# Reworked start of the expert phase: slot selection read straight from the PSUM counts, first gather split by rows, and scratch columns re-laid

A Trainium2 kernel in raw Bass, reviewed for correctness before it was run.

## The reference

~~~python
import jax, jax.numpy as jnp
from jax import lax
import numpy as np
D_MODEL = 1024
BATCH = 1
SEQ = 256
DEPTH = 1
CHUNK = 64
N_MEM = 256
EPS = 1e-6
ROPE_THETA = 10000.0
RET_HEADS = 4
RET_DK = 64
RET_DV = 128
SWA_HEADS = 4
SWA_KV_HEADS = 2
SWA_DH = 64
SWA_WINDOW = 128
SWA_WIN_CHUNKS = SWA_WINDOW // CHUNK
MEM_HEADS = 4
MEM_DH = 64
N_EXPERTS = 32
TOP_K = 4
D_EXPERT = D_MODEL
SWIGLU_LIMIT = 7.0
SWIGLU_ALPHA = 1.702
MOE_BLOCK = 256
RET_QK_W = RET_HEADS * RET_DK
RET_V_W = RET_HEADS * RET_DV
SWA_Q_W = SWA_HEADS * SWA_DH
SWA_KV_W = SWA_KV_HEADS * SWA_DH
MEM_Q_W = MEM_HEADS * MEM_DH
MEM_KV_W = 2 * MEM_HEADS * MEM_DH
MIX_WIDTH = RET_V_W + SWA_Q_W + MEM_Q_W
IN_SPLITS = (RET_QK_W, RET_QK_W, RET_V_W, RET_V_W, SWA_Q_W, SWA_KV_W, SWA_KV_W, MEM_Q_W)
IN_WIDTH = RET_QK_W * 2 + RET_V_W * 2 + SWA_Q_W + SWA_KV_W * 2 + MEM_Q_W
kernel_name = "hybrid_retention_swa_memory_moe_block"
def rms_norm(x, g):
    xf = x.astype(jnp.float32)
    y = xf * lax.rsqrt(jnp.mean(xf * xf, axis=-1, keepdims=True) + EPS)
    return (y * g.astype(jnp.float32)).astype(x.dtype)
def rope_tables(positions, dim):
    inv = ROPE_THETA ** (-jnp.arange(0, dim, 2, dtype=jnp.float32) / dim)
    ang = positions.astype(jnp.float32)[..., None] * inv
    return jnp.cos(ang), jnp.sin(ang)
def apply_rope(x, cos, sin):
    x1, x2 = jnp.split(x.astype(jnp.float32), 2, axis=-1)
    c = cos[:, :, None, :]
    s = sin[:, :, None, :]
    return jnp.concatenate([x1 * c - x2 * s, x2 * c + x1 * s], axis=-1).astype(x.dtype)
def retention(q, k, v, g, positions):
    B, S = q.shape[0], q.shape[1]
    nc = S // CHUNK
    f32 = jnp.float32
    cos, sin = rope_tables(positions, RET_DK)
    q = apply_rope(q, cos, sin).astype(f32)
    k = apply_rope(k, cos, sin).astype(f32) * (RET_DK ** -0.5)
    log_gamma = jnp.log1p(-(2.0 ** (-5.0 - jnp.arange(RET_HEADS, dtype=f32))))
    idx = jnp.arange(CHUNK, dtype=f32)
    intra = jnp.exp(log_gamma[:, None, None] * jnp.abs(idx[:, None] - idx[None, :]))
    q_dec = jnp.exp(log_gamma[:, None] * (idx + 1.0)[None, :]).T
    k_dec = jnp.exp(log_gamma[:, None] * (CHUNK - 1.0 - idx)[None, :]).T
    chunk_dec = jnp.exp(log_gamma * CHUNK)
    qc = q.reshape(B, nc, CHUNK, RET_HEADS, RET_DK)
    kc = k.reshape(B, nc, CHUNK, RET_HEADS, RET_DK)
    vc = v.astype(f32).reshape(B, nc, CHUNK, RET_HEADS, RET_DV)
    scores = jnp.einsum('bnihd,bnjhd->bnhij', qc, kc) * intra
    o_intra = jnp.einsum('bnhij,bnjhe->bnihe', scores, vc)
    kv = jnp.einsum('bnjhd,bnjhe->bnhde', kc * k_dec[None, None, :, :, None], vc)
    def step(state, kv_n):
        return state * chunk_dec[None, :, None, None] + kv_n, state
    _, prev = lax.scan(step, jnp.zeros((B, RET_HEADS, RET_DK, RET_DV), f32), jnp.moveaxis(kv, 1, 0))
    prev = jnp.moveaxis(prev, 0, 1)
    o_inter = jnp.einsum('bnihd,bnhde->bnihe', qc * q_dec[None, None, :, :, None], prev)
    o = (o_intra + o_inter).reshape(B, S, RET_HEADS, RET_DV)
    o = o * lax.rsqrt(jnp.mean(o * o, axis=-1, keepdims=True) + EPS)
    o = jax.nn.silu(g.astype(f32)) * o
    return o.reshape(B, S, RET_V_W).astype(v.dtype)
def sliding_window_attention(q, k, v, q_gain, k_gain, sinks, positions):
    B, S = q.shape[0], q.shape[1]
    nc = S // CHUNK
    grp = SWA_HEADS // SWA_KV_HEADS
    f32 = jnp.float32
    cos, sin = rope_tables(positions, SWA_DH)
    q = apply_rope(rms_norm(q, q_gain), cos, sin)
    k = apply_rope(rms_norm(k, k_gain), cos, sin)
    qc = q.astype(f32).reshape(B, nc, CHUNK, SWA_KV_HEADS, grp, SWA_DH)
    kc = k.astype(f32).reshape(B, nc, CHUNK, SWA_KV_HEADS, SWA_DH)
    vc = v.astype(f32).reshape(B, nc, CHUNK, SWA_KV_HEADS, SWA_DH)
    pad = SWA_WIN_CHUNKS - 1
    pw = ((0, 0), (pad, 0), (0, 0), (0, 0), (0, 0))
    kp = jnp.pad(kc, pw)
    vp = jnp.pad(vc, pw)
    kb = jnp.concatenate([kp[:, w:w + nc] for w in range(SWA_WIN_CHUNKS)], axis=2)
    vb = jnp.concatenate([vp[:, w:w + nc] for w in range(SWA_WIN_CHUNKS)], axis=2)
    logits = jnp.einsum('bnihgd,bnjhd->bnhgij', qc, kb) * (SWA_DH ** -0.5)
    key_chunk = (jnp.arange(nc)[:, None] - pad
                 + (jnp.arange(SWA_WIN_CHUNKS * CHUNK) // CHUNK)[None, :])
    valid = key_chunk >= 0
    logits = jnp.where(valid[None, :, None, None, None, :], logits, -jnp.inf)
    sink = sinks.astype(f32).reshape(SWA_KV_HEADS, grp)[None, None, :, :, None, None]
    m = jnp.maximum(jnp.max(logits, axis=-1, keepdims=True), sink)
    p = jnp.exp(logits - m)
    attn = p / (jnp.sum(p, axis=-1, keepdims=True) + jnp.exp(sink - m))
    o = jnp.einsum('bnhgij,bnjhd->bnihgd', attn, vb)
    return o.reshape(B, S, SWA_Q_W).astype(v.dtype)
def memory_attention(q, mk, mv, q_gain, k_gain):
    B, S = q.shape[0], q.shape[1]
    f32 = jnp.float32
    qn = rms_norm(q, q_gain).astype(f32)
    kn = rms_norm(mk, k_gain).astype(f32)
    logits = jnp.einsum('bshd,bmhd->bhsm', qn, kn) * (MEM_DH ** -0.5)
    attn = jax.nn.softmax(logits, axis=-1)
    o = jnp.einsum('bhsm,bmhd->bshd', attn, mv.astype(f32))
    return o.reshape(B, S, MEM_Q_W).astype(mv.dtype)
def moe_ffn(h, w_router, b_router, w_up, b_up, w_down, b_down):
    B, S, D = h.shape
    T = B * S
    TK = T * TOP_K
    ht = h.reshape(T, D)
    logits = (ht @ w_router + b_router).astype(jnp.float32)
    top_val, top_idx = lax.top_k(logits, TOP_K)
    gates = jax.nn.softmax(top_val, axis=-1)
    flat_e = top_idx.reshape(TK).astype(jnp.int32)
    flat_t = jnp.arange(TK, dtype=jnp.int32) // TOP_K
    flat_g = gates.reshape(TK)
    order = jnp.argsort(flat_e)
    se = flat_e[order]
    counts = jnp.zeros((N_EXPERTS,), jnp.int32).at[flat_e].add(1)
    starts = jnp.cumsum(counts) - counts
    padded = ((counts + MOE_BLOCK - 1) // MOE_BLOCK) * MOE_BLOCK
    pad_ends = jnp.cumsum(padded)
    pad_starts = pad_ends - padded
    dest = pad_starts[se] + (jnp.arange(TK, dtype=jnp.int32) - starts[se])
    n_rows = ((TK + MOE_BLOCK - 1) // MOE_BLOCK) * MOE_BLOCK + N_EXPERTS * MOE_BLOCK
    n_blocks = n_rows // MOE_BLOCK
    row_tok = jnp.full((n_rows,), T, jnp.int32).at[dest].set(flat_t[order])
    row_gate = jnp.zeros((n_rows,), jnp.float32).at[dest].set(flat_g[order])
    block_e = jnp.minimum(
        jnp.searchsorted(pad_ends, jnp.arange(n_blocks, dtype=jnp.int32) * MOE_BLOCK, side='right'),
        N_EXPERTS - 1).astype(jnp.int32)
    h_pad = jnp.concatenate([ht, jnp.zeros((1, D), ht.dtype)], axis=0)
    def expert_block(args):
        e, tok, gate = args
        xb = h_pad[tok]
        hu = xb @ w_up[e] + b_up[e]
        x_glu, x_lin = jnp.split(hu, 2, axis=-1)
        x_glu = jnp.minimum(x_glu, SWIGLU_LIMIT)
        x_lin = jnp.clip(x_lin, -SWIGLU_LIMIT, SWIGLU_LIMIT)
        act = x_glu * jax.nn.sigmoid(SWIGLU_ALPHA * x_glu) * (x_lin + 1.0)
        y = act @ w_down[e] + b_down[e]
        return y * gate[:, None].astype(y.dtype)
    y = lax.map(expert_block, (block_e, row_tok.reshape(n_blocks, MOE_BLOCK),
                               row_gate.reshape(n_blocks, MOE_BLOCK)))
    out = jax.ops.segment_sum(y.reshape(n_rows, D), row_tok, num_segments=T + 1)[:T]
    return out.reshape(B, S, D).astype(h.dtype)
def setup_inputs(seed: int = 0) -> dict:
    key = jax.random.key(seed)
    ks = jax.random.split(key, 24)
    f32 = jnp.float32
    nrm = lambda k, shape, s: jax.random.normal(k, shape, f32) * s
    gain = lambda k, shape: 1.0 + 0.02 * jax.random.normal(k, shape, f32)
    x = jax.random.normal(ks[0], (BATCH, SEQ, D_MODEL), f32)
    mem = jax.random.normal(ks[1], (BATCH, N_MEM, D_MODEL), f32)
    offsets = jax.random.randint(ks[2], (BATCH, 1), 0, 64, dtype=jnp.int32) * CHUNK
    positions = (offsets + jnp.arange(SEQ, dtype=jnp.int32)[None, :]).astype(jnp.int32)
    return {
        "x": x,
        "mem": mem,
        "positions": positions,
        "g_mix": gain(ks[3], (DEPTH, D_MODEL)),
        "g_mem": gain(ks[4], (DEPTH, D_MODEL)),
        "w_in": nrm(ks[5], (DEPTH, D_MODEL, IN_WIDTH), D_MODEL ** -0.5),
        "w_mem_kv": nrm(ks[6], (DEPTH, D_MODEL, MEM_KV_W), D_MODEL ** -0.5),
        "swa_q_gain": gain(ks[7], (DEPTH, SWA_DH)),
        "swa_k_gain": gain(ks[8], (DEPTH, SWA_DH)),
        "swa_sinks": nrm(ks[9], (DEPTH, SWA_HEADS), 0.5),
        "mem_q_gain": gain(ks[10], (DEPTH, MEM_DH)),
        "mem_k_gain": gain(ks[11], (DEPTH, MEM_DH)),
        "w_out": nrm(ks[12], (DEPTH, MIX_WIDTH, D_MODEL), MIX_WIDTH ** -0.5),
        "g_ffn": gain(ks[13], (DEPTH, D_MODEL)),
        "w_router": nrm(ks[14], (DEPTH, D_MODEL, N_EXPERTS), D_MODEL ** -0.5),
        "b_router": nrm(ks[15], (DEPTH, N_EXPERTS), 0.01),
        "w_up": nrm(ks[16], (DEPTH, N_EXPERTS, D_MODEL, 2 * D_EXPERT), D_MODEL ** -0.5),
        "b_up": nrm(ks[17], (DEPTH, N_EXPERTS, 2 * D_EXPERT), 0.01),
        "w_down": nrm(ks[18], (DEPTH, N_EXPERTS, D_EXPERT, D_MODEL), D_EXPERT ** -0.5),
        "b_down": nrm(ks[19], (DEPTH, N_EXPERTS, D_MODEL), 0.01),
    }
def reference(x, mem, positions, g_mix, g_mem, w_in, w_mem_kv, swa_q_gain, swa_k_gain, swa_sinks,
              mem_q_gain, mem_k_gain, w_out, g_ffn, w_router, b_router, w_up, b_up, w_down, b_down):
    B, S = x.shape[0], x.shape[1]
    split_at = []
    acc = 0
    for w in IN_SPLITS[:-1]:
        acc += w
        split_at.append(acc)
    for l in range(DEPTH):
        h = rms_norm(x, g_mix[l])
        proj = h @ w_in[l]
        rq, rk, rv, rg, sq, sk, sv, mq = jnp.split(proj, split_at, axis=-1)
        mkv = rms_norm(mem, g_mem[l]) @ w_mem_kv[l]
        mk, mv = jnp.split(mkv, 2, axis=-1)
        n_mem = mem.shape[1]
        o_ret = retention(rq.reshape(B, S, RET_HEADS, RET_DK), rk.reshape(B, S, RET_HEADS, RET_DK),
                          rv.reshape(B, S, RET_HEADS, RET_DV), rg.reshape(B, S, RET_HEADS, RET_DV),
                          positions)
        o_swa = sliding_window_attention(sq.reshape(B, S, SWA_HEADS, SWA_DH),
                                         sk.reshape(B, S, SWA_KV_HEADS, SWA_DH),
                                         sv.reshape(B, S, SWA_KV_HEADS, SWA_DH),
                                         swa_q_gain[l], swa_k_gain[l], swa_sinks[l], positions)
        o_mem = memory_attention(mq.reshape(B, S, MEM_HEADS, MEM_DH),
                                 mk.reshape(B, n_mem, MEM_HEADS, MEM_DH),
                                 mv.reshape(B, n_mem, MEM_HEADS, MEM_DH),
                                 mem_q_gain[l], mem_k_gain[l])
        x = x + jnp.concatenate([o_ret, o_swa, o_mem], axis=-1) @ w_out[l]
        x = x + moe_ffn(rms_norm(x, g_ffn[l]), w_router[l], b_router[l], w_up[l], b_up[l],
                        w_down[l], b_down[l])
    return x
_drawn_inputs = setup_inputs
def setup_inputs(seed=0):
    import zlib
    import numpy as np
    out = dict(_drawn_inputs(seed))
    spreads = {}
    factors = {'g_mem': 7.977,
     'swa_q_gain': 19.191,
     'swa_k_gain': 27.685,
     'swa_sinks': 8.0,
     'mem_q_gain': 6.196,
     'mem_k_gain': 5.577,
     'b_up': 36.727,
     'b_down': 42.49,
     'g_ffn': 4.505,
     'b_router': 7.242}
    for name, (base, spread) in spreads.items():
        noise = np.random.default_rng([zlib.crc32(name.encode()), seed]).standard_normal(out[name].shape)
        drawn = base * np.exp(spread * noise) if base else spread * noise
        out[name] = __import__('jax').numpy.asarray(drawn.astype(out[name].dtype))
    for name, factor in factors.items():
        out[name] = (out[name] * factor).astype(out[name].dtype)
    return out
~~~

## The kernel before

This version passed the check below.

Parts that the change does not touch are left out, as marked.

~~~python
from contextlib import ExitStack
import numpy as np
import concourse.bass as bass
from concourse import mybir
P = 128
CHUNK = 64
EPS = 1e-6
ROPE_THETA = 10000.0
RET_HEADS, RET_DV = 4, 128
SWA_HEADS, SWA_KV_HEADS = 4, 2
MEM_HEADS = 4
DH = 64
TOP_K = 4
LIMIT = 7.0
ALPHA = 1.702
SCALE = DH ** -0.5
MASKED = -1e30
FAR = 1e9
GONE = 3.0e38
SLOTS = 64
RING = 12
SLOT_COLS = 4096
# ... lines 23 to 25 left out
ALU = mybir.AluOpType
ACT = mybir.ActivationFunctionType
AX_X = mybir.AxisListType.X
TWO_PI_HI = 6.28125
TWO_PI_MID = float(np.float32(np.round((2 * np.pi - TWO_PI_HI) * 2.0 ** 20) / 2.0 ** 20))
TWO_PI_LO = float(np.float32(2 * np.pi - TWO_PI_HI - TWO_PI_MID))
ROUND = 12582912.0
PI = float(np.float32(np.pi)) - 2.0 ** -22
CONST_WIDTHS = {"ident": P, "iota": SLOTS, "half": 2, "row": 18, "before": P, "inv": DH // 2, "band": 6, "dist": 3 * P}
CONST_AT = {}
CONST_COLS = 0
# ... lines 37 to 39 left out
KEPT_CONSTS, EARLY_CONSTS, NARROW_CONSTS = CONST_AT["row"][1], CONST_AT["before"][1], CONST_AT["band"][1]
ROW_WIDTHS = {"swa_q": DH, "swa_k": DH, "mem_q": DH, "mem_k": DH, "sinks": SWA_HEADS, "b_router": 32}
ROW_AT = {}
ROW_COLS = 0
# ... lines 44 to 46 left out
GAIN_ROWS = ROW_AT["sinks"][0]
# ... lines 48 to 72 left out
def layer_kernel(nc, x, mem, x_turned, mem_turned, positions, w_mq, w_in, w_mem_kv, small_params, w_out_rows, w_router, w_moe, b_up,
                 b_down, constants, out):
    _, S, D = x.shape
    E = w_router.shape[2]
    F = b_up.shape[2] // 2
    TILES = S // P
    KD = D // P
    KF = F // P
    PAIRS = E // 2
    BLOCKS = S // SLOTS
    N = 512
    MQ_BANKS = RV_BANKS = RET_O_BANKS = (2, 7)
    MIXED_BANKS = (0, 1, 3, 4)
    HEAD_BANKS = (5, 6, 0, 1)
    RET_BANKS = (2, 7, 3, 4)
    H2_BANKS, H2_LAST = (2, 7, 5, 6), 3
    ROUTE_BANKS, COUNT_BANKS = (2, 5), (2, 4)
    FIRST_GATHER_BANKS, GATHER_BANKS = (1, 3, 4, 4), (3, 1)
    DOWN_BANKS, TURN_BANKS, BACK_BANK = (0, 2), (0, 1), 2
    RESULT_BANKS = (4, 5, 6, 7)
    assert (S, D, F, E) == (256, 1024, 1024, P // 4) and mem.shape[1] == S
    MIX_CHUNKS = 8
    UP_CHUNKS = KD
    DOWN_CHUNKS = KF // 2
    PAIR_CHUNKS = UP_CHUNKS + DOWN_CHUNKS
    TWOS = PAIR_CHUNKS // 2
    assert RING == PAIR_CHUNKS
    FIRST_ORDER = (0, 1, 4, 5, 2, 3, 6, 7, 8, 9, 10, 11)
    SECOND_PIECES = {0: (3, 4), **{j: (0, 4, 8) for j in range(1, 6)}, 9: (3, 8)}
    THIRD_PIECES = (0, 3, 4, 8)
    LATE_SLOT = 10
    MOVED, MOVED_SLOT, MOVED_BANKS = 3 * 512, 9, (6, 7, 5)
    LATE_PIECES = ((2048, 4096), (0, 1024), (1024, 2048))
    TWO_LOADS = [int(sum(1 + (len(LATE_PIECES) - 1 if j == LATE_SLOT else j == LATE_SLOT + 1) + (len(SECOND_PIECES[j]) - 1 if j in SECOND_PIECES else 1)
                         for j in (2 * d, 2 * d + 1))) + (d in (0, MOVED_SLOT // 2)) for d in range(TWOS)]
    BDOWN_PAIR = 8
    WIDE = (4, 12)
    FIRST_PIECES = (0, 1, 2, 4, KD)
    GAIN_COLS = 3 * KD
    FILLING = 8
    with ExitStack() as ctx:
        def sb(name, shape, dt=F32):
            return ctx.enter_context(nc.sbuf_tensor(name, shape, dt))
        def sem(name):
            return ctx.enter_context(nc.semaphore(name))
        psum = ctx.enter_context(nc.psum_tensor("psum", [P, 8, N], F32))
# ... lines 119 to 121 left out
        at = [RING * SLOT_COLS]
        def carve(cols):
            at[0] += cols
            assert at[0] < everything.shape[1]
# ... lines 126 to 149 left out
        expert_start = at[0]
        XT_cols, early_half, sig = carve(KD * P), carve(KF * P + D), carve(N)
        actT_cols, Y = early_half[:, 0:KF * P], early_half[:, KF * P:]
        XT, actT = (a.rearrange("p (k s) -> p k s", k=KD) for a in (XT_cols, actT_cols))
        glu, lin = Y[:, 0:N], Y[:, N:2 * N]
        def borrowed(buffer, *widths):
            at, parts = 0, []
            for n in widths:
                parts.append(buffer[:, at:at + n])
                at += n
            assert at <= buffer.shape[1]
            return parts
        angle, cos2, sin2, cosr, sinr, pos_f = borrowed(XT_cols, 4 * TILES * (DH // 2), *[TILES * DH] * 4, TILES)
        angle = angle.rearrange("p (a t n) -> p a t n", a=4, t=TILES)
        cos2, sin2, cosr, sinr = (tiles(a) for a in (cos2, sin2, cosr, sinr))
        pos_i = pos_f.bitcast(I32)
        wr, = borrowed(back_cols, KD * E)
        gain_rows, = borrowed(actT_cols, GAIN_ROWS)
        router, narrow_const, late_rows = borrowed(sig, TILES * E * 5 + SLOTS, NARROW_CONSTS - EARLY_CONSTS, ROW_COLS - GAIN_ROWS)
        wr = wr.rearrange("p (k e) -> p k e", k=KD)
        logits, chosen, spared, powers, spots = (tiles(router[:, i * TILES * E:(i + 1) * TILES * E]) for i in range(5))
        iota_one = router[:, TILES * E * 5:]
        ones, before = borrowed(sel_and_gated[:, TILES * P:], P, P)
        small, = borrowed(gatesT_cols, 256)
        dist, = borrowed(Y, CONST_COLS - NARROW_CONSTS)
        swa_gain, = borrowed(sig, 6 * DH)
        swa_gain = swa_gain.rearrange("p (h d) -> p h d", h=6)
        w_mq_sb, mem_sb = taken(0, KD * 256, TILES * D)
        w_mq_sb = w_mq_sb.rearrange("p (k n) -> p k n", k=KD)
        mem_sb = mem_sb.rearrange("p (t d) -> p t d", t=TILES)
        w_group = [everything[:, n * SLOT_COLS:(n + 1) * SLOT_COLS] for n in (1, 2, 3, 9)]
        w_mem = everything[:, 10 * SLOT_COLS:11 * SLOT_COLS]
        memT_cols, mv, decay = taken(5, KD * S, 512, RET_HEADS * 3 * P)
        rv, retP_cols, rqk, rkT = taken(6, 1024, RET_HEADS * 3 * P, 1024, 512)
# ... lines 184 to 208 left out
        used = [0]
        def cols(n):
            used[0] += n
            assert used[0] <= small.shape[1]
            return small[:, used[0] - n:used[0]]
        ss_mem, rs_mem = cols(TILES), cols(TILES)
        ss_x, rs_x = cols(TILES), cols(TILES)
        ss_mk, rs_mk = cols(8), cols(8)
        ss_mq, rs_mq = cols(8), cols(8)
        ss_s, rs_s = cols(12), cols(12)
        ss_ret, rs_ret = cols(8), cols(8)
        ss_half = cols(5)
        mem_max, mem_neg, mem_sum, mem_inv = cols(8), cols(8), cols(8), cols(8)
        swa_max, swa_neg, swa_sum, swa_sink, swa_inv = cols(8), cols(8), cols(8), cols(8), cols(8)
        minus_half = cols(16)
        posf = cols(TILES)
        top_v = cols(32).rearrange("p (t j) -> p t j", t=TILES)
        top_neg, top_sum, top_inv = cols(TILES), cols(TILES), cols(TILES)
        top_g = cols(8).rearrange("p (t j) -> p t j", t=TILES)
        count_f = cols(1)
        def constant(name):
            lo, hi = CONST_AT[name]
            return const[:, lo:hi] if hi <= KEPT_CONSTS else narrow_const[:, lo - EARLY_CONSTS:hi - EARLY_CONSTS]
        def parameter(name):
            lo, hi = ROW_AT[name]
            return gain_rows[:, lo:hi] if hi <= GAIN_ROWS else late_rows[:, lo - GAIN_ROWS:hi - GAIN_ROWS]
        ident = constant("ident")
        ones_ready = sem("ones_ready")
        const_in, x_in, mem_in = (
            sem("const_in"), [sem("x_in0"), sem("x_in1")], [sem("mem_in0"), sem("mem_in1")])
        params_in, router_in = sem("params_in"), sem("router_in")
        xT_in, memT_in = [sem(f"xT_in{i}") for i in range(len(FIRST_PIECES) - 1)], sem("memT_in")
        swa_w_in = [sem(f"swa_w_in{i}") for i in range(len(FIRST_PIECES) - 1)]
        expert_biases_in, out_written = sem("expert_biases_in"), sem("out_written")
        w_mq_in, w_mem_in = sem("w_mq_in"), sem("w_mem_in")
# ... lines 244 to 275 left out
        RET_READ, MEM_READ, SWA_READ = TILES, TILES + 1, TILES + 2
        cat_mem, cat_swa, ret_gated, ret_turned, cat_ret = (
            sem("cat_mem"), sem("cat_swa"), sem("ret_gated"), sem("ret_turned"), sem("cat_ret"))
        x2_half, h2_half, h2T_half, xt_first = sem("x2_half"), sem("h2_half"), sem("h2T_half"), sem("xt_first")
        mixed, x2_ready = sem("mixed"), sem("x2_ready")
        h2_turned, h2T_ready, routed, top_ready, top_exp = (
            sem("h2_turned"), sem("h2T_ready"), sem("routed"), sem("top_ready"), sem("top_exp"))
        chosen_ready, gates_ready, placed, count_ready = (
            sem("chosen_ready"), sem("gates_ready"), sem("placed"), sem("count_ready"))
        gates_turned, counted = sem("gates_turned"), sem("counted")
        sel_first = sem("sel_first")
        sel_ready, gated_ready, whose_ready = sem("sel_ready"), sem("gated_ready"), sem("whose_ready")
        biased, gathered, xt_ready = sem("biased"), sem("gathered"), sem("xt_ready")
        gathered_two = sem("gathered_two")
        moved = sem("moved")
        glu_ready, lin1_ready = sem("glu_ready"), sem("lin1_ready")
        sig_ready, act_ready = sem("sig_ready"), sem("act_ready")
        up_done = sem("up_done")
        up_read = sem("up_read")
        gatesT_ready, bdown_used = sem("gatesT_ready"), sem("bdown_used")
        gated_turned, back_ready = sem("gated_turned"), sem("back_ready")
        act_turned, actT_ready = sem("act_turned"), sem("actT_ready")
        y_half = sem("y_half")
        down_half, y_ready, combined, y_added = sem("down_half"), sem("y_ready"), sem("combined"), sem("y_added")
        def pair_used(q):
            return q * PAIR_CHUNKS + (MIX_CHUNKS + PAIR_CHUNKS)
# ... lines 302 to 316 left out
        def _(sp):
# ... lines 318 to 322 left out
            for t in range(TILES):
                sp.dma_start(xy[:, t], x[0, t * P:(t + 1) * P, :]).then_inc(x_in[t], 16)
            sp.dma_start(pos_i, positions).then_inc(const_in, 16)
            sp.dma_start(gain_rows, small_params[:, 0:GAIN_ROWS]).then_inc(params_in, 16)
            sp.dma_start(late_rows, small_params[:, GAIN_ROWS:]).then_inc(params_in, 16)
            sp.dma_start(slots[0][:, 0:2048], w_mq).then_inc(w_mq_in, 16)
            sp.dma_start(memT_cols, mem_turned.rearrange("p k n -> p (k n)")).then_inc(memT_in, 16)
# ... lines 330 to 332 left out
            sp.dma_start(const, constants[:, 0:KEPT_CONSTS]).then_inc(const_in, 16)
            sp.dma_start(before, constants[:, KEPT_CONSTS:EARLY_CONSTS]).then_inc(const_in, 16)
            sp.dma_start(narrow_const, constants[:, EARLY_CONSTS:NARROW_CONSTS]).then_inc(const_in, 16)
            sp.dma_start(dist, constants[:, NARROW_CONSTS:]).then_inc(const_in, 16)
            for n in range(3):
                sp.dma_start(w_group[n], w_in[n]).then_inc(w_group_in[n], 16)
# ... lines 339 to 376 left out
            for half in range(2):
# ... lines 378 to 380 left out
                sp.dma_start(slots[11][:, part], chunk(11)[:, part]).then_inc(two_in[5], 16)
            sp.wait_ge(moved, len(MOVED_BANKS))
            sp.dma_start(slots[MOVED_SLOT][:, 0:MOVED], chunk(PAIR_CHUNKS)[:, 0:MOVED]).then_inc(two_in[0], 16)
            def wait_used(q, j):
# ... lines 385 to 388 left out
            def second_pair():
# ... lines 390 to 402 left out
                for c0, c1 in zip(THIRD_PIECES, THIRD_PIECES[1:]):
# ... lines 404 to 412 left out
                    sp.dma_start(slots[0][:, part], chunk(2 * PAIR_CHUNKS)[:, part]
                                 ).then_inc(two_in[0] if c0 else second_half_in, 16)
            def pair(q, p, single=0, begun=(0, 0, 0)):
                for d in range(TWOS):
                    if d < single:
                        for i, done in enumerate((two_in[d], odd_in[d])):
                            if i >= begun[d]:
                                wait_used(q, 2 * d + i)
                                sp.dma_start(slots[2 * d + i], chunk(q * PAIR_CHUNKS + 2 * d + i)).then_inc(done, 16)
                    else:
                        wait_used(q, 2 * d + 1)
# ... lines 424 to 433 left out
            def pair_before_last():
                q = PAIRS - 2
                for i, done in enumerate((two_in[0], odd_in[0])):
                    wait_used(q, i)
                    sp.dma_start(slots[i], chunk(q * PAIR_CHUNKS + i)).then_inc(done, 16)
                for d in range(1, TWOS - 2):
                    wait_used(q, 2 * d + 1)
                    sp.dma_start(two_slots[d], two_of_pair(q, d)).then_inc(two_in[d], 16)
                    credit(d)
                for j, done in zip(range(UP_CHUNKS, PAIR_CHUNKS), (two_in[4], odd_in[4], two_in[5], quarters_in[0])):
                    wait_used(q, j)
                    sp.dma_start(slots[j], chunk(q * PAIR_CHUNKS + j)).then_inc(done, 16)
                for arrived in (tenth_half_in, *quarters_in[1:]):
                    sp.sem_inc(arrived, 16)
            def last_pair():
                q = PAIRS - 1
                for j in range(UP_CHUNKS):
                    wait_used(q, j)
                    done = (odd_in if j % 2 else two_in)[j // 2]
                    sp.dma_start(slots[j], chunk(q * PAIR_CHUNKS + j)).then_inc(done, 16)
                for n in range(2):
                    for i in range(DOWN_CHUNKS):
# ... lines 456 to 460 left out
                        for k, done in enumerate(arrived):
                            first = n * SLOT_COLS // 2 + k * size
                            part = slice(first, first + size)
                            sp.dma_start(slots[j][:, part], chunk(q * PAIR_CHUNKS + j)[:, part]).then_inc(done, 16)
            def store_result():
                for n in range(2):
# ... lines 467 to 485 left out
        def _(pool):
# ... lines 487 to 492 left out
            step(nc.gpsimd.memset(minus_half, -0.5))
            def root(name, summed, done, ss, rs, width):
                n = ss.shape[1]
                pool.wait_ge(summed, done)
                step(nc.gpsimd.tensor_scalar(ss, ss, 1.0 / width, EPS, ALU.mult, ALU.add))
                nc.gpsimd.tensor_tensor(rs, ss, minus_half[:, 0:n], ALU.pow).then_inc(rstd[name], 1)
# ... lines 499 to 508 left out
            for t in range(TILES):
                last = 2 + t
                if t == 1:
                    pool.wait_ge(squares["ffn"], 4)
                    step(nc.gpsimd.tensor_tensor(ss_half[:, 1:2], ss_half[:, 1:2], ss_half[:, 3:4], ALU.add))
                    last = 4
                pool.wait_ge(squares["ffn"], last + 1)
                step(nc.gpsimd.tensor_tensor(ss_half[:, t:t + 1], ss_half[:, t:t + 1], ss_half[:, last:last + 1], ALU.add))
                nc.gpsimd.tensor_tensor(rs_ffn[:, t:t + 1], ss_half[:, t:t + 1], minus_half[:, 0:1], ALU.pow
                                        ).then_inc(rstd["ffn"], 1)
        @block.scalar
        def _(act):
# ... lines 521 to 639 left out
            act.wait_ge(routed, TILES)
            act.wait_ge(chosen_ready, TILES)
            for i, b in enumerate(MOVED_BANKS):
                nc.scalar.activation(psum[:, b], slots[MOVED_SLOT][:, i * N:(i + 1) * N], ACT.Copy).then_inc(moved, 1)
            act.wait_ge(moved, len(MOVED_BANKS))
            act.wait_ge(slot_used, MIX_CHUNKS + 1)
            for i, b in enumerate(MOVED_BANKS):
# ... lines 647 to 650 left out
            def pair(q, bdown=False):
                for i in range(2):
                    act.wait_ge(glu_ready, 2 * q + (i + 1))
                    nc.scalar.activation(sig, glu, ACT.Sigmoid, scale=ALPHA).then_inc(sig_ready, 1)
                    if i == 0:
                        act.wait_ge(gated_turned, q + 1)
# ... lines 657 to 685 left out
        def _(dve):
            V = nc.vector
            count = [0]
            def step(ins):
                count[0] += 1
                ins.then_inc(dve_step, 1)
                dve.wait_ge(dve_step, count[0])
            def turned_gain(dst, src, gain0, k0, kn, n):
                g = norm_gain[:, gain0 + k0:gain0 + k0 + kn].unsqueeze(2).to_broadcast([P, kn, n])
                return V.tensor_tensor(dst, src.rearrange("p (k n) -> p k n", k=kn), g, ALU.mult)
            for i, k in enumerate(reversed(range(KD))):
                if i in FIRST_PIECES:
                    dve.wait_ge(xT_in[FIRST_PIECES.index(i)], 16)
                V.tensor_scalar(hT[:, k], hT[:, k], norm_gain[:, k:k + 1], None, ALU.mult).then_inc(hT_ready, 1)
            dve.wait_ge(const_in, 16 * 5)
            step(V.tensor_copy(posf, pos_i))
# ... lines 702 to 722 left out
            for t in range(TILES):
                V.tensor_scalar(cosr[:, t], cos2[:, t], rs_x[:, t:t + 1], None, ALU.mult)
                last = V.tensor_scalar(sinr[:, t], sin2[:, t], rs_x[:, t:t + 1], None, ALU.mult)
            last.then_inc(rotation_ready, 1)
            def heads(a, n):
                return a.rearrange("p (h d) -> p h d", h=n)
            def per_head(a, n, width=DH):
                return a.unsqueeze(2).to_broadcast([P, n, width])
            def over_heads(a, n):
                return a.unsqueeze(1).to_broadcast([P, n, a.shape[1]])
            def head_sums(name, src, ss, done, n):
                dve.wait_ge(squares[name], done)
                V.tensor_reduce(ss, heads(src, n), AX_X, ALU.add).then_inc(sums[name], 1)
            def normed(dst, src, rs, row_rs, n):
                step(V.tensor_scalar(rs, rs, row_rs, None, ALU.mult))
# ... lines 738 to 828 left out
            def add_mixed(c):
# ... lines 830 to 832 left out
                for lo, hi, ready in parts:
                    part = xy[:, t, n * N + lo:n * N + hi]
                    V.tensor_tensor(part, psum[:, MIXED_BANKS[c], lo:hi], part, ALU.add).then_inc(ready, 1)
            def take_h2(c):
                i, t = c // 2, c % 2
                if c == 3:
# ... lines 839 to 841 left out
                    dve.wait_ge(h2_turned, c + 1)
                    turned_gain(hT[:, 6:8, t * P:(t + 1) * P], psum[:, H2_LAST, 0:2 * P], 2 * KD, 6, 2, P
                                ).then_inc(h2T_ready, 1)
                    return
                dve.wait_ge(h2_turned, c + 1)
                turned_gain(hT[:, 4 * i:4 * i + 4, t * P:(t + 1) * P], psum[:, H2_BANKS[c]], 2 * KD, 4 * i, 4, P
                            ).then_inc(h2T_ready, 1)
            def choose(t):
                dve.wait_ge(routed, t + 1)
                dve.wait_ge(rstd["ffn"], t + 1)
                step(V.scalar_tensor_tensor(out=logits[:, t], in0=psum[:, ROUTE_BANKS[t], 0:E], scalar=rs_ffn[:, t:t + 1],
                                            in1=parameter("b_router"), op0=ALU.mult, op1=ALU.add))
                step(V.max(top_v[:, t, 0:8], logits[:, t]))
                step(V.match_replace(spared[:, t], top_v[:, t].rearrange("p (a b) -> p a b", b=8)[:, :, 0:TOP_K],
                                     logits[:, t], -GONE))
                V.tensor_scalar(chosen[:, t], spared[:, t], -GONE, None, ALU.is_equal).then_inc(chosen_ready, 1)
                V.tensor_scalar(top_neg[:, t:t + 1], top_v[:, t, 0:1], -1.0, None, ALU.mult).then_inc(top_ready, 1)
            def weigh(t):
                dve.wait_ge(top_exp, t + 1)
                step(V.reciprocal(top_inv[:, t:t + 1], top_sum[:, t:t + 1]))
                V.scalar_tensor_tensor(out=gates[:, t], in0=powers[:, t], scalar=top_inv[:, t:t + 1], in1=chosen[:, t],
                                       op0=ALU.mult, op1=ALU.mult).then_inc(gates_ready, 1)
            def build_whose(p):
                V.tensor_scalar(whose.rearrange("p (e s) -> p e s", e=2),
                                constant("half").unsqueeze(2).to_broadcast([P, 2, SLOTS]), constant("row")[:, bass.ds(p, 1)], None,
                                ALU.is_equal).then_inc(whose_ready, 1)
            def place_and_select(t):
                dve.wait_ge(placed, t + 1)
                step(V.scalar_tensor_tensor(out=spots[:, t], in0=psum[:, COUNT_BANKS[t], 64:64 + E], scalar=1.0,
                                            in1=chosen[:, t], op0=ALU.add, op1=ALU.mult))
                for e in range(2):
                    last = V.tensor_scalar(sel[:, t, e * SLOTS:(e + 1) * SLOTS], iota_one, spots[:, t, e:e + 1],
                                           rs_ffn[:, t:t + 1], ALU.is_equal, ALU.mult)
                last.then_inc((sel_first, sel_ready)[t], 1)
            V.memset(top_v[:, :, 8:8 + TOP_K], GONE)
            V.tensor_scalar(iota_one, constant("iota"), 1.0, None, ALU.add)
            build_whose(0)
            add_mixed(0)
            add_mixed(1)
            take_h2(0)
            take_h2(1)
            add_mixed(2)
            take_h2(2)
            choose(0)
            place_and_select(0)
            add_mixed(3)
            take_h2(3)
            weigh(0)
# ... lines 890 to 892 left out
            def build_sel(q):
                for t in range(TILES):
                    for e in range(2):
                        last = V.tensor_scalar(sel[:, t, e * SLOTS:(e + 1) * SLOTS], constant("iota"),
                                               place[:, t, bass.ds(2 * q + e, 1)], rs_ffn[:, t:t + 1],
                                               ALU.is_equal, ALU.mult)
                last.then_inc(sel_ready, 1)
            def build_gated(q, p):
                for t in range(TILES):
                    for e in range(2):
                        last = V.tensor_scalar(gated[:, t, e * SLOTS:(e + 1) * SLOTS], constant("iota"),
                                               place[:, t, bass.ds(2 * q + e, 1)], gates[:, t, bass.ds(2 * p + e, 1)],
                                               ALU.is_equal, ALU.mult)
                last.then_inc(gated_ready, 1)
            def take_gathered(q, i, banks=GATHER_BANKS):
                dve.wait_ge(gathered, 2 * q + (i + 1))
                turned_gain(XT[:, 4 * i:4 * i + 4], psum[:, banks[i]], 2 * KD, 4 * i, 4, P).then_inc(xt_ready, 1)
            for b in range(BLOCKS):
                last = V.tensor_scalar(place[:, :, b * E:(b + 1) * E], spots, -1.0 - b * SLOTS, None, ALU.add)
            step(last)
            weigh(1)
            dve.wait_ge(gathered_two, 1)
            turned_gain(XT[:, 0:2], psum[:, FIRST_GATHER_BANKS[0], 0:2 * P], 2 * KD, 0, 2, P).then_inc(xt_first, 1)
            dve.wait_ge(gathered, 1)
            turned_gain(XT[:, 2:4], psum[:, FIRST_GATHER_BANKS[1], 2 * P:4 * P], 2 * KD, 2, 2, P).then_inc(xt_ready, 1)
            dve.wait_ge(counted, 1)
            step(V.tensor_reduce(count_f, psum[:, 4, 256:256 + E], AX_X, ALU.max))
            V.tensor_copy(count_i, count_f[0:1]).then_inc(count_ready, 1)
            take_gathered(0, 1, FIRST_GATHER_BANKS[2:])
            def pair(q, p, first=False):
                if not first:
                    for i in range(2):
                        take_gathered(q, i)
                build_sel(q + 1)
                if not first:
                    dve.wait_ge(back_ready, q)
                build_gated(q, p)
                for i in range(2):
                    dve.wait_ge(up_done, 4 * q + (2 * i + 1))
                    V.tensor_scalar(glu, psum[:, i], LIMIT, None, ALU.min).then_inc(glu_ready, 1)
                    dve.wait_ge(up_done, 4 * q + (2 * i + 2))
                    V.tensor_scalar(lin, psum[:, 2 + i], LIMIT, -LIMIT, ALU.min, ALU.max).then_inc(up_read, 1)
                    dve.wait_ge(up_read, 2 * q + (i + 1))
                    V.scalar_tensor_tensor(out=lin, in0=lin, scalar=1.0, in1=glu, op0=ALU.add, op1=ALU.mult
                                           ).then_inc(lin1_ready, 1)
                    dve.wait_ge(lin1_ready, 2 * q + (i + 1))
                    dve.wait_ge(sig_ready, 2 * q + (i + 1))
                    V.tensor_tensor(sig, lin, sig, ALU.mult).then_inc(act_ready, 1)
                    if i == 0:
                        dve.wait_ge(act_ready, 2 * q + 1)
                        dve.wait_ge(biased, q + 1)
                        build_whose(p + 1)
            def add_result(done):
                for c in range(4):
                    n, t = c // 2, c % 2
                    dve.wait_ge(combined, done - 3 + c)
                    part = xy[:, t, n * N:(n + 1) * N]
                    V.tensor_tensor(part, psum[:, RESULT_BANKS[c]], part, ALU.add).then_inc(y_added, 1)
            pair(0, 0, first=True)
            with dve.Fori(1, PAIRS) as q:
# ... lines 953 to 959 left out
        def _(pe):
# ... lines 961 to 982 left out
            for t in range(TILES):
# ... lines 984 to 988 left out
                mm.then_inc(mkv_done, 1)
            def project(n, t, b, done, steps=range(KD), used=0):
                pe.wait_ge(w_group_in[n], 16)
                for k in steps:
# ... lines 993 to 996 left out
                if k == KD - 1:
                    mm.then_inc(done, 1)
            project(0, 0, 3, rqk_done, used=3)
            project(0, 1, 4, rqk_done)
            pe.wait_ge(mq_ready, 1)
            project(1, 0, RV_BANKS[0], rv_done, used=1)
            def turn_heads(src, b, groups, done):
                for g in range(groups):
                    for t in range(TILES):
                        c = g * 256 + t * P
                        mm = turn(psum[:, b, c:c + P], src(t, g))
                mm.then_inc(done, 1)
            pe.wait_ge(const_in, 16 * 5)
            pe.wait_ge(mk_ready, 2)
# ... lines 1011 to 1145 left out
            def count(t):
                here = psum[:, COUNT_BANKS[t], 64:64 + E]
                if t == 1:
                    pe.matmul(here, ones, chosen[:, 0], start=True, stop=False)
                pe.wait_ge(chosen_ready, t + 1)
                pe.matmul(here, before, chosen[:, t], start=t == 0, stop=True).then_inc(placed, 1)
            pe.wait_ge(swaPT_ready, 4)
            pe.wait_ge(w_out_in[0], 16)
# ... lines 1154 to 1180 left out
            def bias(p, banks, start=False):
# ... lines 1182 to 1185 left out
                return mm
            def gather(q, ks=range(KD), banks=GATHER_BANKS):
                pe.wait_ge(sel_ready, q + 1)
                for k in ks:
                    c = (k % 4) * P
                    for t in range(TILES):
                        mm = pe.matmul(psum[:, banks[k // 4], c:c + P], xy[:, t, k * P:(k + 1) * P], sel[:, t],
                                       start=t == 0, stop=t == TILES - 1)
                    if k % 4 == 3:
                        mm.then_inc(gathered, 1)
            def gather_first(t, ks, done=None):
                pe.wait_ge((sel_first, sel_ready)[t], 1)
                for k in ks:
                    c = (k % 4) * P
                    mm = pe.matmul(psum[:, FIRST_GATHER_BANKS[k // 2], c:c + P], xy[:, t, k * P:(k + 1) * P], sel[:, t],
                                   start=t == 0 and k == ks[0], stop=t == 1, skip_group_check=True)
                if t == 1:
                    mm.then_inc(done, 1)
            gather_first(0, range(2))
            gather_first(0, range(2, KD // 2))
            count(1)
            pe.wait_ge(expert_biases_in, 16 * 4)
            pe.wait_ge(whose_ready, 1)
            bias(0, (0, 2), start=True)
            gather_first(1, range(2), gathered_two)
            gather_first(1, range(2, KD // 2), gathered)
            def count_all():
                pe.matmul(psum[:, 4, 256:256 + E], ones, chosen[:, 0], start=True, stop=False)
                pe.matmul(psum[:, 4, 256:256 + E], ones, chosen[:, 1], start=False, stop=True).then_inc(counted, 1)
            def turn_gates():
                pe.wait_ge(count_ready, 1)
                pe.wait_ge(gates_ready, TILES)
                for t in range(TILES):
                    mm = turn(psum[0:E, 4, t * P:(t + 1) * P], gates[:, t])
                mm.then_inc(gates_turned, 1)
            def combine(q, cs=range(4), start=False):
                pe.wait_ge(back_ready, q + 1)
                for c in cs:
                    n, t = c // 2, c % 2
                    pe.wait_ge(y_ready, 2 * q + (n + 1))
# ... lines 1226 to 1241 left out
            def wait_chunk(q, j, first, second=False):
                if first:
                    if j % 2 == 0:
                        pe.wait_ge(two_in[j // 2], 16 * (len(LATE_PIECES) + 2) if j == LATE_SLOT else 32)
                elif j % 2 == 0:
                    if j == 0 and not second:
# ... lines 1248 to 1281 left out
            def pair(q, p, first=False, second=False, bdown=False, next_too=False, last_one=False, own=False):
                half = UP_CHUNKS // 2
                order = FIRST_ORDER[:UP_CHUNKS] if first else range(UP_CHUNKS)
                if not first:
# ... lines 1286 to 1293 left out
                    bias(p, (0, 2), start=True)
                    pe.wait_ge(xt_ready, 2 * q + (2 if at_once else 1))
                    if at_once:
                        bias(p, (1, 3), start=True).then_inc(biased, 1)
                for place, j in enumerate(order):
                    if j == 2 and (second or last_one):
                        if second:
                            gather(q, range(KD // 2, KD))
                        combine(q - 1, (2, 3) if second else range(4), start=second)
                        pe.wait_ge(xt_ready, 2 * q + 2)
                        bias(p, (1, 3), start=True).then_inc(biased, 1)
                    if first and j == 0:
                        pe.wait_ge(xt_first, 1)
                    elif first and j == 1:
                        pe.wait_ge(xt_ready, 1)
                    elif first and j == 2:
                        pe.wait_ge(xt_ready, 2)
                    if j == UP_CHUNKS - 1:
                        if first:
# ... lines 1313 to 1321 left out
                    for i in range(1 if first and j == 0 else 2):
# ... lines 1323 to 1325 left out
                        for part in range(2):
                            bank = j // half + 2 * part
                            for e in range(2):
# ... lines 1329 to 1331 left out
                                if second and j + i == 0 and column < MOVED:
                                    rows = slots[MOVED_SLOT]
                                mm = pe.matmul(psum[r:r + SLOTS, bank], XT[:, k, r:r + SLOTS],
                                               rows[:, column:column + N],
                                               start=first and k == 0 and j >= half,
                                               stop=k == KD - 1, skip_group_check=True)
                                if place > 0 and order[place - 1] == half - 1 and i + part + e == 0:
                                    mm.then_inc(slot_used, 1)
                            if last and i == 1:
                                mm.then_inc(up_done, 1)
                        if i == 0 and (first and 0 < j < 6 or second and j == 0):
                            mm.then_inc(half_used, 1)
                        if first and i == 0 and j == half + 1:
                            pe.wait_ge(count_ready, 1)
                            gather_first(0, range(KD // 2, KD))
                            gather_first(1, range(KD // 2, KD), gathered)
                        elif first and i == 0 and j == 1:
                            count_all()
                        elif first and i == 0 and j == 2:
                            turn_gates()
                    if not last:
                        mm.then_inc(slot_used, 1)
                    if first and j == half - 2:
                        pe.wait_ge(early_half_in, 16)
                        for part in range(2):
                            for e in range(2):
                                r = e * SLOTS
                                column = (2 * part + e) * N
                                pe.matmul(psum[r:r + SLOTS, 2 * part], XT[:, 1, r:r + SLOTS],
                                          early_half[:, column:column + N], start=False, stop=False,
                                          skip_group_check=True)
                pe.wait_ge(back_ready, q + 1)
                if last_one:
                    last_down(q)
                    return
                for i in range(DOWN_CHUNKS):
                    if i == 1:
# ... lines 1369 to 1379 left out
                    if first and UP_CHUNKS + i == MOVED_SLOT:
                        pe.wait_ge(moved, 2 * len(MOVED_BANKS))
                    for n in range(2):
                        if not first and i == DOWN_CHUNKS - 2 and n == 1:
# ... lines 1384 to 1442 left out
def kernel(**inputs):
# ... lines 1444 to 1462 left out
    args = [nc.dram_tensor(f"in_{name}", a.shape, mybir.dt.from_np(a.dtype), kind="ExternalInput").ap()
            for name, a in arrays.items()]
    out = nc.dram_tensor("out_0", arrays["x"].shape, F32, kind="ExternalOutput").ap()
# ... lines 1466 to 1469 left out
~~~

## The change

The change shortens the path from routing to the first expert matmul. The selection matrix compares `constant("iota")` directly with the PSUM prefix count and multiplies by a prepared `rs_chosen`, so `spots` and the shifted `iota_one` leave the critical path. The first gather is cut into row 0, rows 2 and 3, and a deferred row 1. Row 1 and the all-token count then run between up-projection matmuls in bank 4.

~~~diff
--- before.py
+++ after.py
@@ -86,9 +86,10 @@
     HEAD_BANKS = (5, 6, 0, 1)
     RET_BANKS = (2, 7, 3, 4)
     H2_BANKS, H2_LAST = (2, 7, 5, 6), 3
     ROUTE_BANKS, COUNT_BANKS = (2, 5), (2, 4)
-    FIRST_GATHER_BANKS, GATHER_BANKS = (1, 3, 4, 4), (3, 1)
+    FIRST_ROWS = (0,), (2, 3)
+    FIRST_GATHER_BANKS, GATHER_BANKS = (1, 4, 3, 3, 4, 4, 4, 4), (3, 1)
     DOWN_BANKS, TURN_BANKS, BACK_BANK = (0, 2), (0, 1), 2
     RESULT_BANKS = (4, 5, 6, 7)
     assert (S, D, F, E) == (256, 1024, 1024, P // 4) and mem.shape[1] == S
     MIX_CHUNKS = 8
@@ -164,12 +165,11 @@
         cos2, sin2, cosr, sinr = (tiles(a) for a in (cos2, sin2, cosr, sinr))
         pos_i = pos_f.bitcast(I32)
         wr, = borrowed(back_cols, KD * E)
         gain_rows, = borrowed(actT_cols, GAIN_ROWS)
-        router, narrow_const, late_rows = borrowed(sig, TILES * E * 5 + SLOTS, NARROW_CONSTS - EARLY_CONSTS, ROW_COLS - GAIN_ROWS)
+        router, narrow_const, late_rows = borrowed(sig, TILES * E * 5, NARROW_CONSTS - EARLY_CONSTS, ROW_COLS - GAIN_ROWS)
         wr = wr.rearrange("p (k e) -> p k e", k=KD)
         logits, chosen, spared, powers, spots = (tiles(router[:, i * TILES * E:(i + 1) * TILES * E]) for i in range(5))
-        iota_one = router[:, TILES * E * 5:]
         ones, before = borrowed(sel_and_gated[:, TILES * P:], P, P)
         small, = borrowed(gatesT_cols, 256)
         dist, = borrowed(Y, CONST_COLS - NARROW_CONSTS)
         swa_gain, = borrowed(sig, 6 * DH)
@@ -224,8 +224,9 @@
         posf = cols(TILES)
         top_v = cols(32).rearrange("p (t j) -> p t j", t=TILES)
         top_neg, top_sum, top_inv = cols(TILES), cols(TILES), cols(TILES)
         top_g = cols(8).rearrange("p (t j) -> p t j", t=TILES)
+        rs_chosen = cols(2 * TILES).rearrange("p (t e) -> p t e", t=TILES)
         count_f = cols(1)
         def constant(name):
             lo, hi = CONST_AT[name]
             return const[:, lo:hi] if hi <= KEPT_CONSTS else narrow_const[:, lo - EARLY_CONSTS:hi - EARLY_CONSTS]
@@ -285,9 +286,9 @@
         gates_turned, counted = sem("gates_turned"), sem("counted")
         sel_first = sem("sel_first")
         sel_ready, gated_ready, whose_ready = sem("sel_ready"), sem("gated_ready"), sem("whose_ready")
         biased, gathered, xt_ready = sem("biased"), sem("gathered"), sem("xt_ready")
-        gathered_two = sem("gathered_two")
+        gathered_part = sem("gathered_part")
         moved = sem("moved")
         glu_ready, lin1_ready = sem("glu_ready"), sem("lin1_ready")
         sig_ready, act_ready = sem("sig_ready"), sem("act_ready")
         up_done = sem("up_done")
@@ -855,8 +856,10 @@
                 step(V.match_replace(spared[:, t], top_v[:, t].rearrange("p (a b) -> p a b", b=8)[:, :, 0:TOP_K],
                                      logits[:, t], -GONE))
                 V.tensor_scalar(chosen[:, t], spared[:, t], -GONE, None, ALU.is_equal).then_inc(chosen_ready, 1)
                 V.tensor_scalar(top_neg[:, t:t + 1], top_v[:, t, 0:1], -1.0, None, ALU.mult).then_inc(top_ready, 1)
+                dve.wait_ge(chosen_ready, t + 1)
+                step(V.tensor_scalar(rs_chosen[:, t], chosen[:, t, 0:2], rs_ffn[:, t:t + 1], None, ALU.mult))
             def weigh(t):
                 dve.wait_ge(top_exp, t + 1)
                 step(V.reciprocal(top_inv[:, t:t + 1], top_sum[:, t:t + 1]))
                 V.scalar_tensor_tensor(out=gates[:, t], in0=powers[:, t], scalar=top_inv[:, t:t + 1], in1=chosen[:, t],
@@ -866,16 +869,16 @@
                                 constant("half").unsqueeze(2).to_broadcast([P, 2, SLOTS]), constant("row")[:, bass.ds(p, 1)], None,
                                 ALU.is_equal).then_inc(whose_ready, 1)
             def place_and_select(t):
                 dve.wait_ge(placed, t + 1)
+                for e in range(2):
+                    last = V.tensor_scalar(sel[:, t, e * SLOTS:(e + 1) * SLOTS], constant("iota"),
+                                           psum[:, COUNT_BANKS[t], 64 + e:65 + e], rs_chosen[:, t, e:e + 1],
+                                           ALU.is_equal, ALU.mult)
+                last.then_inc((sel_first, sel_ready)[t], 1)
                 step(V.scalar_tensor_tensor(out=spots[:, t], in0=psum[:, COUNT_BANKS[t], 64:64 + E], scalar=1.0,
                                             in1=chosen[:, t], op0=ALU.add, op1=ALU.mult))
-                for e in range(2):
-                    last = V.tensor_scalar(sel[:, t, e * SLOTS:(e + 1) * SLOTS], iota_one, spots[:, t, e:e + 1],
-                                           rs_ffn[:, t:t + 1], ALU.is_equal, ALU.mult)
-                last.then_inc((sel_first, sel_ready)[t], 1)
             V.memset(top_v[:, :, 8:8 + TOP_K], GONE)
-            V.tensor_scalar(iota_one, constant("iota"), 1.0, None, ALU.add)
             build_whose(0)
             add_mixed(0)
             add_mixed(1)
             take_h2(0)
@@ -910,16 +913,17 @@
             for b in range(BLOCKS):
                 last = V.tensor_scalar(place[:, :, b * E:(b + 1) * E], spots, -1.0 - b * SLOTS, None, ALU.add)
             step(last)
             weigh(1)
-            dve.wait_ge(gathered_two, 1)
-            turned_gain(XT[:, 0:2], psum[:, FIRST_GATHER_BANKS[0], 0:2 * P], 2 * KD, 0, 2, P).then_inc(xt_first, 1)
-            dve.wait_ge(gathered, 1)
-            turned_gain(XT[:, 2:4], psum[:, FIRST_GATHER_BANKS[1], 2 * P:4 * P], 2 * KD, 2, 2, P).then_inc(xt_ready, 1)
+            for i, (ks, done) in enumerate(zip((*FIRST_ROWS, (1,)), (xt_first, xt_ready, xt_first))):
+                dve.wait_ge(gathered if i == 2 else gathered_part, 1 if i == 2 else i + 1)
+                k, kn = ks[0], len(ks)
+                turned_gain(XT[:, k:k + kn], psum[:, FIRST_GATHER_BANKS[k], k * P:(k + kn) * P], 2 * KD, k, kn, P
+                            ).then_inc(done, 1)
             dve.wait_ge(counted, 1)
             step(V.tensor_reduce(count_f, psum[:, 4, 256:256 + E], AX_X, ALU.max))
             V.tensor_copy(count_i, count_f[0:1]).then_inc(count_ready, 1)
-            take_gathered(0, 1, FIRST_GATHER_BANKS[2:])
+            take_gathered(0, 1, FIRST_GATHER_BANKS[3:])
             def pair(q, p, first=False):
                 if not first:
                     for i in range(2):
                         take_gathered(q, i)
@@ -1196,21 +1200,22 @@
             def gather_first(t, ks, done=None):
                 pe.wait_ge((sel_first, sel_ready)[t], 1)
                 for k in ks:
                     c = (k % 4) * P
-                    mm = pe.matmul(psum[:, FIRST_GATHER_BANKS[k // 2], c:c + P], xy[:, t, k * P:(k + 1) * P], sel[:, t],
+                    mm = pe.matmul(psum[:, FIRST_GATHER_BANKS[k], c:c + P], xy[:, t, k * P:(k + 1) * P], sel[:, t],
                                    start=t == 0 and k == ks[0], stop=t == 1, skip_group_check=True)
                 if t == 1:
                     mm.then_inc(done, 1)
-            gather_first(0, range(2))
-            gather_first(0, range(2, KD // 2))
+            for ks in FIRST_ROWS:
+                gather_first(0, ks)
             count(1)
             pe.wait_ge(expert_biases_in, 16 * 4)
             pe.wait_ge(whose_ready, 1)
             bias(0, (0, 2), start=True)
-            gather_first(1, range(2), gathered_two)
-            gather_first(1, range(2, KD // 2), gathered)
+            for ks, done in zip(FIRST_ROWS, (gathered_part, gathered_part)):
+                gather_first(1, ks, done)
             def count_all():
+                pe.wait_ge(xt_first, 2)
                 pe.matmul(psum[:, 4, 256:256 + E], ones, chosen[:, 0], start=True, stop=False)
                 pe.matmul(psum[:, 4, 256:256 + E], ones, chosen[:, 1], start=False, stop=True).then_inc(counted, 1)
             def turn_gates():
                 pe.wait_ge(count_ready, 1)
@@ -1345,15 +1350,19 @@
                             pe.wait_ge(count_ready, 1)
                             gather_first(0, range(KD // 2, KD))
                             gather_first(1, range(KD // 2, KD), gathered)
                         elif first and i == 0 and j == 1:
+                            gather_first(0, (1,))
+                            gather_first(1, (1,), gathered)
+                        elif first and i == 0 and j == half:
                             count_all()
                         elif first and i == 0 and j == 2:
                             turn_gates()
                     if not last:
                         mm.then_inc(slot_used, 1)
                     if first and j == half - 2:
                         pe.wait_ge(early_half_in, 16)
+                        pe.wait_ge(xt_first, 2)
                         for part in range(2):
                             for e in range(2):
                                 r = e * SLOTS
                                 column = (2 * part + e) * N
~~~

## The check

The check is the build for the chip, then a run in the instruction-level simulator with its race detector on. The run must end, and the outputs must be finite and agree with the reference within bounds. The ways it can end:

A. it passes
B. a data race: two accesses to the same memory (SBUF, PSUM or DRAM) that nothing orders, a PSUM bank conflict among them
C. a semaphore race: a wait that different increments can meet, or an increment or clear that is not ordered with a wait and can change what the wait sees
D. deadlock or hang: instructions wait on each other for ever, whether the build finds the cycle, the simulator stops, or the run times out
E. NaN or inf turns up in an output or on the way
F. wrong values: finite, but they differ from the reference by more than the check allows
G. a read of memory that was never written or still holds another tile's data, or an access out of bounds
H. the build refuses the kernel: no space, an operand or instruction that the hardware rules do not allow, or a check of the builder such as low-precision accumulation
I. the chip stops the program with an error

## The review, before the run

**Scratch columns in `sig` (least trusted).** `sig` is 512 wide. `borrowed` hands out columns from 0 each time it is called, so separate calls on one buffer overlap on purpose.

- Before, `router` took 2·32·5 + 64 = 384 columns, `narrow_const` 384:422 and `late_rows` 422:458.
- A second call, `swa_gain, = borrowed(sig, 6 * DH)`, takes 0:384. That overlaid only `router`, whose contents come after the attention.
- Dropping `+ SLOTS` makes `router` 320 wide. `narrow_const` becomes 320:358 (`inv` 320:352, `band` 352:358). `late_rows` becomes 358:394 (`sinks` 358:362, `b_router` 362:394).
- `swa_gain` still ends at 384, so its sixth head, 320:384, now lies on `inv`, `band`, `sinks` and the first 22 entries of `b_router`.

Both blocks are loaded early: `late_rows` directly after `gain_rows`, `narrow_const` with the constants. `swa_gain` is evidently filled from the `gain_rows` parameters, after those loads. The later reads then see k-gains near 27.

`choose` reads `parameter("b_router")`, so 22 of 32 experts would gain roughly +27 in their logits. The true biases are about 0.07 in size, so routing changes. The sinks, and probably the band mask, are replaced as well. All these values are finite. No assert compares separate `borrowed` calls, so the build does not object.

The code that writes `swa_gain` is not shown. If DVE writes it, the visible `dve.wait_ge(const_in, 16 * 5)` and program order separate it from the constant load, and the result is wrong values. If ACT writes it without waiting for `const_in`, the detector could report a race with the DMA or with DVE's read of `inv`.

**Selection arithmetic.** `(iota == count) * (chosen * rs)` equals the old `(iota + 1 == (count + 1) * chosen) * rs`. `rs_chosen` waits for `chosen_ready`, and its `step` completes before use.

**PSUM pointer scalar.** The Trainium skill's PSUM page says pointer scalars do not count against the single PSUM tensor input. Both scalars are fp32. A small builder risk remains.

**`small`.** The total is 226 columns of 256. `gatesT` can overwrite it only after `count_ready`, well after `rs_chosen` was read.

**`spots` now follows the select increments.**
- For tile 0 it reads bank 2 after `sel_first`. PE's `bias(0, (0, 2), start=True)` comes after `count(1)`, which waits for `chosen_ready` 2. DVE raises that only after the stepped `spots(0)`.
- For tile 1 it reads bank 4. PE's row-1 gather comes after `xt_first` 1 and `xt_ready` 1, both raised after the stepped `spots(1)`.

**Banks 1 and 3.** Row 0 uses bank 1 and rows 2 and 3 use bank 3. `j == 4` restarts both banks, after PE has waited `xt_first` 1 and `xt_ready` 1. The two gather groups there are not cleared between tiles.

**Bank 4.**
- Row 1 goes to columns 128:256, and both tiles are issued together.
- `count_all` waits `xt_first` 2 before its `start=True`.
- Rows 4 to 7 wait `count_ready`.
- `turn_gates` runs at `j == 2`, after `xt_ready` 2.

**Counts.**
- `gathered_part` is 1 then 2.
- `gathered` is 1 for row 1 and 2 for rows 4 to 7.
- `xt_first` reaches 2 and `xt_ready` reaches 2 before `j == 2`.
- Later pairs see the same totals as before.

**Order and hang.** The PE order is 0, 1, 4, 5, 2, and so on. Row 1 is gathered within chunk 1. `count_all` follows the k=0 matmuls of chunk 4, before its k=1 matmuls need `XT[:, 1]`. DVE takes row 1 before waiting for `counted`. There is no cycle. The early-half matmul also waits `xt_first` 2.

**Reuse.** `ones` sits in the `gated` area, and `build_gated` comes after `counted`. `build_sel` comes after `gathered` 2. `chosen` in `sig` is read before the first sigmoid can write there. `FIRST_GATHER_BANKS[3:]` gives bank 4 at index 1, as needed.

The synchronisation closes. The column overlap does not.

Chances: A 5%, B 18%, C 1%, D 1%, E 2%, F 68%, G 1%, H 4%, I 0%.

Forecast: F

## The result

The version gave wrong values.

~~~text
output 0 (1, 256, 1024): relative error 6.780e-01 (under 2e-2 is asked for); farthest at (0, 244, 1016): -24.671728134155273 for 34.140663146972656
~~~

## The repair

A later version passed the same check. Against the failing version:

~~~diff
--- before.py
+++ after.py
@@ -160,19 +160,19 @@
                 at += n
             assert at <= buffer.shape[1]
             return parts
         angle, cos2, sin2, cosr, sinr, pos_f = borrowed(XT_cols, 4 * TILES * (DH // 2), *[TILES * DH] * 4, TILES)
         angle = angle.rearrange("p (a t n) -> p a t n", a=4, t=TILES)
         cos2, sin2, cosr, sinr = (tiles(a) for a in (cos2, sin2, cosr, sinr))
         pos_i = pos_f.bitcast(I32)
         wr, = borrowed(back_cols, KD * E)
         gain_rows, = borrowed(actT_cols, GAIN_ROWS)
-        router, narrow_const, late_rows = borrowed(sig, TILES * E * 5, NARROW_CONSTS - EARLY_CONSTS, ROW_COLS - GAIN_ROWS)
+        router, narrow_const, late_rows = borrowed(sig, 6 * DH, NARROW_CONSTS - EARLY_CONSTS, ROW_COLS - GAIN_ROWS)
         wr = wr.rearrange("p (k e) -> p k e", k=KD)
         logits, chosen, spared, powers, spots = (tiles(router[:, i * TILES * E:(i + 1) * TILES * E]) for i in range(5))
         ones, before = borrowed(sel_and_gated[:, TILES * P:], P, P)
         small, = borrowed(gatesT_cols, 256)
         dist, = borrowed(Y, CONST_COLS - NARROW_CONSTS)
         swa_gain, = borrowed(sig, 6 * DH)
         swa_gain = swa_gain.rearrange("p (h d) -> p h d", h=6)
         w_mq_sb, mem_sb = taken(0, KD * 256, TILES * D)
         w_mq_sb = w_mq_sb.rearrange("p (k n) -> p k n", k=KD)
~~~

## Why

The fault is one line of column bookkeeping: `router, narrow_const, late_rows = borrowed(sig, TILES * E * 5, NARROW_CONSTS - EARLY_CONSTS, ROW_COLS - GAIN_ROWS)`. Each call of `borrowed` starts at column 0 of its buffer, so two calls on `sig` lie on top of each other. The other call is `swa_gain, = borrowed(sig, 6 * DH)`, which takes columns 0:384.

Before the change, `router` was 2·32·5 + 64 = 384 columns wide. That width held five routing tables and `iota_one`, and it also kept the two constant blocks clear of `swa_gain`. `narrow_const` began at 384, exactly where `swa_gain` ends, and `late_rows` followed at 422.

The change no longer needed `iota_one` and removed its `+ SLOTS`. `router` shrank to 320, so both later blocks moved down by 64.

By the printed widths, `inv` now lies at 320:352, `band` at 352:358, `sinks` at 358:362 and `b_router` at 362:394. The sixth head of `swa_gain`, columns 320:384, covers all of the first three and the first 22 entries of `b_router`.

The constants and rows are loaded early, by `sp.dma_start(narrow_const, ...)` and `sp.dma_start(late_rows, ...)`. If `swa_gain` is filled after those loads, later readers find attention gains. `choose` takes `in1=parameter("b_router")` as an added bias.

The biases have a spread near 0.07. A key gain, if that is what the sixth head holds, is near 27.7. Adding that to 22 of 32 experts keeps the other ten almost entirely out of the top four. With four experts drawn evenly, only about C(22,4)/C(32,4) = 20% of tokens would keep their routing. An output error of 6.780e-01, in finite numbers, fits that.

The run reported wrong values and no race.

The repair sets the first width to `6 * DH` = 384. `narrow_const` returns to 384:422 and `late_rows` to 422:458, as in the version that passed. The five router tables still use only 320 columns, and the remaining 64 serve as a gap.

This cures the overlap rather than hiding it. The width is now tied to the buffer it must clear.

It is also the only changed line. The selection against the PSUM count, `rs_chosen`, `FIRST_ROWS`, the deferred row 1 and the moved `count_all` all stay in the version that passed, so none of them caused this failure.

Three things are not settled. The code that fills `swa_gain` is left out, and so are the reads of `sinks` and `band`. The opposite order, a load landing on top of the sixth head, would also give finite wrong values and would be cured by the same line. How much of the error comes from the router bias, the sinks, the band or the gains is not run.

## On a chip

Yes: the two views are the same SBUF bytes, so whichever write comes later would replace the other's data on a chip too, giving wrong output without any error. This rests on the column arithmetic in the code; no chip run is shown.

## The review in hindsight

The review was right. What decided it was treating the two `borrowed` calls on `sig` as overlays that share column 0. It then put the new width against the old: 384 columns had matched the end of `swa_gain`, and 320 did not.

It followed the shifted columns to a visible reader, `in1=parameter("b_router")`, and from there to a finite change in routing. That led to F rather than E or G.

Its clearing of the synchronisation also held under the check, since the repair left every semaphore and bank line of the change in place and passed.

One step was looser than it read. "`swa_gain` is evidently filled from the `gain_rows` parameters, after those loads" depends on lines that are left out, and so does the claim that the sixth head holds key gains. The review did say that the writer is not shown, and it kept a share for B on that account. The letter did not depend on it, because either order of ordered writes corrupts one of the two tenants, if the overwritten one is still to be read.

## What to carry to other kernels

When a scratch buffer is carved by several independent calls that all start at offset zero, removing one piece shifts every later piece of that call. Recompute the new offsets against every other view of the same buffer, not only against the buffer's size: here the only assert in `borrowed`, `at <= buffer.shape[1]`, held while two live tenants overlapped. A piece that looks dead may also be serving as padding, so state that padding by the width it must clear, as the repair does with `6 * DH`. A run with no race reported does not clear such an overlap, as this one shows.
